# A change to a kernel

A Trainium2 kernel in Tile for eight cores. Each change is traced through the code before it is run; then its result is given, and at the end why.

## The inputs

From the reference program:

~~~python
D_MODEL = 1024
BATCH = 1
SEQ = 512
DEPTH = 1
HEAD_DIM = 64
Q_BLOCK = 128
NORM_EPS = 1e-6
REL_BUCKETS = 32
REL_MAX_DIST = 2048
A_HEADS = 8
A_IDX_HEADS = 4
A_IDX_DIM = 64
A_TOPK_MAX = 256
B_HEADS = 8
B_KV_HEADS = 2
B_GROUP = B_HEADS // B_KV_HEADS
B_CMP_LEN = 32
B_CMP_STRIDE = 16
B_SEL_LEN = 64
B_SEL_TOPK_MAX = 16
B_WINDOW = 512
B_Q_BLOCK = 64
C_GROUPS = ((128, 1), (512, 4), (2048, 16))
C_HEADS_PER_GROUP = 4
C_HEADS = C_HEADS_PER_GROUP * len(C_GROUPS)
C_PAD = 2048
REL_HEADS = A_HEADS + B_HEADS + C_HEADS
D_FF = ((8 * D_MODEL + 3 * 256 - 1) // (3 * 256)) * 256
IN_SIZES = (
    A_HEADS * HEAD_DIM,
    HEAD_DIM,
    HEAD_DIM,
    A_IDX_HEADS * A_IDX_DIM,
    A_IDX_DIM,
    A_IDX_HEADS,
    B_HEADS * HEAD_DIM,
    6 * B_KV_HEADS * HEAD_DIM,
    3 * B_HEADS,
    3 * C_HEADS * HEAD_DIM,
    3 * D_MODEL,
)
IN_TOTAL = sum(IN_SIZES)
kernel_name = "hybrid_dsa_nsa_dilated_gated_block"
_gather_rows = jax.vmap(lambda a, i: a[i])
def setup_float32(seed: int = 0) -> dict:
    key = jax.random.key(0)
    ks = jax.random.split(key, 14)
    def nrm(k, shape, scale):
        return jax.random.normal(k, shape, jnp.float32) * scale
    return {
        "x": nrm(ks[0], (BATCH, SEQ, D_MODEL), 1.0),
        "norm1_g": 1.0 + nrm(ks[1], (DEPTH, D_MODEL), 0.1),
        "norm2_g": 1.0 + nrm(ks[2], (DEPTH, D_MODEL), 0.1),
        "w_in": nrm(ks[3], (DEPTH, D_MODEL, IN_TOTAL), D_MODEL ** -0.5),
        "qk_norm_g": 1.0 + nrm(ks[4], (DEPTH, 6, HEAD_DIM), 0.1),
        "nsa_cmp_pos": nrm(ks[5], (DEPTH, 2, B_CMP_LEN, HEAD_DIM), 0.5),
        "nsa_cmp_w": nrm(ks[6], (DEPTH, 2, B_CMP_LEN, HEAD_DIM, HEAD_DIM), (B_CMP_LEN * HEAD_DIM) ** -0.5),
        "w_branch_a": nrm(ks[7], (DEPTH, A_HEADS * HEAD_DIM, D_MODEL), (A_HEADS * HEAD_DIM) ** -0.5),
        "w_branch_b": nrm(ks[8], (DEPTH, B_HEADS * HEAD_DIM, D_MODEL), (B_HEADS * HEAD_DIM) ** -0.5),
        "w_branch_c": nrm(ks[9], (DEPTH, C_HEADS_PER_GROUP * HEAD_DIM, D_MODEL), (C_HEADS_PER_GROUP * HEAD_DIM) ** -0.5),
        "w_out": nrm(ks[10], (DEPTH, D_MODEL, D_MODEL), D_MODEL ** -0.5),
        "w_ffn_in": nrm(ks[11], (DEPTH, D_MODEL, 2 * D_FF), D_MODEL ** -0.5),
        "w_ffn_out": nrm(ks[12], (DEPTH, D_FF, D_MODEL), D_FF ** -0.5),
        "rel_bias": nrm(ks[13], (REL_BUCKETS, REL_HEADS), 0.5),
    }
def setup_float32(seed=0):
    import zlib
    import numpy as np
    out = dict(_drawn_inputs(seed))
    spreads = {}
    factors = {}
    for name, (base, spread) in spreads.items():
        noise = np.random.default_rng([zlib.crc32(name.encode()), seed]).standard_normal(out[name].shape)
        drawn = base * np.exp(spread * noise) if base else spread * noise
        out[name] = jnp.asarray(drawn.astype(out[name].dtype))
    for name, factor in factors.items():
        out[name] = (out[name] * factor).astype(out[name].dtype)
    return out
def setup_inputs():
    return {k: jnp.asarray(v).astype(jnp.bfloat16) for k, v in setup_float32(0).items()}
~~~

## The kernel

This version passes the check below. Parts that the changes do not touch are left out, as marked.

~~~python
import math
import ml_dtypes
import numpy as np
import concourse.bass as bass
from concourse import mybir
A = mybir.AluOpType
F = mybir.ActivationFunctionType
AX = mybir.AxisListType
BF = mybir.dt.bfloat16
FP = mybir.dt.float32
NEG = -1e30
C8 = ("core_a", "core_b", "hbm")
EPS = 1e-6
NBIS = 13
# ... lines 15 to 23 left out
def _bucket(dist):
    n = np.maximum(dist, 0)
    nf = np.maximum(n, 1).astype(np.float32)
    large = 16 + (np.log(nf / np.float32(16)) / np.float32(math.log(2048 / 16)) * np.float32(16)).astype(np.int32)
    return np.where(n < 16, n, np.minimum(large, 31))
def _onehot(dist, valid):
    oh = np.zeros((33, len(dist)), np.float32)
    for i, (d, v) in enumerate(zip(dist, valid)):
        if v:
            oh[_bucket(np.array(d)), i] = 1.0
# ... lines 34 to 36 left out
def _consts():
    bf = ml_dtypes.bfloat16
    p = np.arange(128)
    ident = np.eye(128)
    flip = ident[:, ::-1]
    blk = (p[:, None] // 64 == p[None, :] // 64) / 64.0
    ones = np.ones((128, 128))
    big = np.zeros((128, 256))
    big[np.arange(64), np.arange(64)] = 1e30
    big[np.arange(64), np.arange(64) + 192] = 1e30
    cm = np.zeros((128, 4, 32))
    for i in range(4):
        t = 128 * i + p
        cm[:, i, :] = np.where(16 * np.arange(32)[None, :] + 31 <= t[:, None], 0.0, NEG)
    cA = np.concatenate([ident, flip, blk, ones, ones, cm.reshape(128, 128), big], 1).astype(bf)
    u = np.arange(640)
    ohab = _onehot(511 - u, 511 - u >= 0)
    u = np.arange(1025)
    ohc0 = _onehot(511 - u, (511 - u >= 0) & (511 - u <= 128))
    u = np.arange(256)
    ohc1 = _onehot(4 * (127 - u), 127 - u >= 0)
    ohc2 = _onehot(4 * (127 - u), (127 - u >= 0) & ((127 - u) % 4 == 0))
    ohs = np.concatenate([ohab, ohc1, ohc2], 1).astype(bf)
    v = np.arange(960)
    im = np.where(v[None, :] - 448 > np.arange(64)[:, None], NEG, 0.0).astype(bf)
    ct = np.zeros((128, 8, 8), np.float32)
    for r in range(8):
        f1 = ((p < 64) & (r == 0)).astype(np.float32)
        f3 = np.full(128, float(r in (3, 5)), np.float32)
        ct[:, r, 0] = f1
        ct[:, r, 1] = f3
        ct[:, r, 2] = 1 - f1 - f3
        ct[:, r, 3] = -0.5 * (f1 + f3)
# ... lines 70 to 76 stand in the diff
    x, out = ins["x"], outs[0]
    w_in = ins["w_in"]
    cA_n, ohs_n, ohc0_n, im_n, ct_n, st_n = _consts()
    cA_d = nc.inline_tensor(cA_n, name="c_a")
    ohs_d = nc.inline_tensor(ohs_n, name="c_ohs")
    ohc0_d = nc.inline_tensor(ohc0_n, name="c_ohc0")
    im_d = nc.inline_tensor(im_n, name="c_im")
    ct_d = nc.inline_tensor(ct_n, name="c_ct")
# ... lines 85 to 90 left out
    with es:
        pool = es.enter_context(tc.sbuf_pool(name="sb", bufs=1))
        rot = es.enter_context(tc.sbuf_pool(name="rot", bufs=2))
        ps = es.enter_context(tc.psum_pool(name="ps", bufs=1))
        BUFS = {"S": 3, "mm": 2, "PT": 2, "O": 1}
        def pst(tag, shape=(128, 512), dt=FP):
            return ps.tile(list(shape), dt, tag=tag, bufs=BUFS[tag], name=tag)
        kvall = pool.tile([128, 8, 512], BF, name="kvall")
        cmpall = pool.tile([128, 8, 32], BF, name="cmpall")
        mc = pool.tile([128, 8, 512], BF, name="mc")
        mskall = mc[0:64]
# ... lines 102 to 108 left out
        every = [kvall, cmpall] + oAB + zall + x2all + ssall + pall + fall
        cc = es.enter_context(tc.collective(
            replica_groups=groups, shared_outs=[e[:] for e in every] + [mskall, oC], sems=16))
        sems = list(cc.sems)
        nsem = [0]
        def exch(dst, src, **kw):
            k = nsem[0]
            nsem[0] += 1
            cc.remote_dma_broadcast_einops(dst, src, remote_sem=sems[k], **kw)
            cc.wait_inc(sems[k], 16, acquire=[dst])
# ... lines 119 to 127 left out
        ident, flip, blk, ones = (cA[:, 128 * i:128 * i + 128] for i in range(4))
# ... lines 129 to 145 left out
        ct = pool.tile([128, 8], FP, name="ct")
# ... lines 147 to 156 left out
        def ld(dst, src, after=None):
# ... lines 158 to 162 left out
            flight.append(i)
            return i
        def wload(dst, off, n, after=None):
            ld(dst, w_in[0, :, bass.ds(off, n)].rearrange("(k p) c -> p k c", p=128), after)
# ... lines 167 to 175 left out
        w_ak = wtile(128, "w_ak")
        wload(w_ak[:, :, 0:64], pid * 64, 64)
        wload(w_ak[:, :, 64:128], jj * 64 + C_K, 64)
# ... lines 179 to 187 left out
        w_bq = wtile(128, "w_bq")
        wload(w_bq[:, :, 0:64], pid * 64 + 964, 64)
# ... lines 190 to 198 left out
        epst = pool.tile([128, 1], FP, name="epst")
        nc.vector.memset(epst[:], EPS)
        def fill(n, tag="O"):
            if n:
                t = pst(tag)
                for _ in range(n):
                    nc.tensor.matmul(t[:], ident, cA[:, 0:512], start=True, stop=True)
        hT = pool.tile([128, 8, 512], BF, name="hT")
        hn = pool.tile([128, 4, 1024], BF, name="hn", tag="big1")
        ss = pool.tile([128, 4, 3], FP, name="ss")
        gall = pool.tile([128, 15], FP, name="gall")
        kvx = pool.tile([128, 544], BF, name="kvx")
        g1f, qkf, g2f = gall[:, 0:8], gall[:, 8:14], gall[:, 14:15]
# ... lines 212 to 218 stand in the diff
            nc.tensor.matmul(gp[:, 8:15], gr[:], ident[0:7, 0:7], start=True, stop=True)
            nc.vector.tensor_copy(gall[:, 8:15], gp[:, 8:15])
            nc.vector.tensor_copy(kvx[:, 512:544], gp[:, 16:48])
        fill(5)
        tlo = [pst("mm" if kk < 2 else "S", (128, 2, 256), BF) for kk in range(4)]
        thi = []
        def stats(i):
            junk = rot.tile([128, 1024], BF, name="junk", tag="ri")
            nc.scalar.activation(junk[:, 0:512], xt[:, i, 0:512], F.Square, accum_out=ss[:, i, 0:1])
            nc.vector.scalar_tensor_tensor(junk[:, 512:], xt[:, i, 512:], 1.0, xt[:, i, 512:], A.mult, A.mult, accum_out=ss[:, i, 1:2])
            nc.vector.tensor_scalar(ss[:, i, 1:2], ss[:, i, 1:2], 1.0 / 1024, EPS, A.mult, A.add)
            nc.scalar.activation(ss[:, i, 2:3], ss[:, i, 0:1], F.Ln, scale=1.0 / 1024, bias=ss[:, i, 1:2])
# ... lines 231 to 237 stand in the diff
            if k // 2 % 2:
                nc.vector.tensor_scalar(d, t, g1f[:, k:k + 1], None, A.mult)
            else:
                nc.scalar.activation(d, t, F.Copy, scale=g1f[:, k:k + 1])
        vrow = pool.tile([5, 2176], BF, name="vrow", tag="b3")
        def vmm(src, n, tag):
            bp = pst(tag)
            nc.tensor.matmul(bp[0:5, 0:n], relc[:], src, start=True, stop=True)
            return bp
# ... lines 247 to 270 stand in the diff
            return hT[:, k, bass.ds(pid * 64, 64)]
        def parity(k):
            return hT[:, k, bass.ds(par, 256, step=2)]
        class Norm:
            def __init__(self, src, dst, gain, n, p0=0, p1=128, expscale=-0.5, perm=False):
                self.__dict__.update(locals())
            def sq_(self):
                p0, p1, n = self.p0, self.p1, self.n
                self.sq = rot.tile([128, 512], BF, name="sq")
                nc.scalar.activation(self.sq[p0:p1, 0:n], self.src, F.Square)
            def ms_(self):
                p0, p1, n = self.p0, self.p1, self.n
                self.ms = pst("PT")
                nc.tensor.matmul(self.ms[p0:p1, 0:n], blk[p0:p1, p0:p1], self.sq[p0:p1, 0:n], start=True, stop=True)
                self.ri = rot.tile([128, 512], FP, name="ri", tag="ri")
                nc.scalar.activation(self.ri[p0:p1, 0:n], self.ms[p0:p1, 0:n], F.Ln, bias=epst[p0:p1])
                nc.scalar.activation(self.ri[p0:p1, 0:n], self.ri[p0:p1, 0:n], F.Exp, scale=self.expscale)
            def out_(self):
                p0, p1, n = self.p0, self.p1, self.n
                def view(a):
                    return a.rearrange("p (v b) -> p b v", b=2) if self.perm else a
                if isinstance(self.dst, tuple):
                    for hh, d in enumerate(self.dst):
                        sl = slice(64 * hh, 64 * hh + 64)
                        nc.vector.scalar_tensor_tensor(d, view(self.src[sl]), self.gain[sl], view(self.ri[sl, 0:n]), A.mult, A.mult)
                else:
                    return nc.vector.scalar_tensor_tensor(self.dst, view(self.src), self.gain, view(self.ri[p0:p1, 0:n]), A.mult, A.mult)
        imask = pool.tile([64, 512], BF, name="imask")
        nc.gpsimd.dma_start(out=imask[:], in_=im_d[:, bass.ds(448 - pid * 64, 512)])
        stc = pool.tile([128, 16], FP, name="stc")
# ... lines 301 to 309 left out
        cmt = pool.tile([128, 32], BF, name="cmt")
        for z_ in (k1z[64:128], q2z[0:64], k2T[0:64], cmt[:]):
            nc.gpsimd.memset(z_, 0.0)
        t1 = pst("mm")
        proj(t1[:], lambda k: w_ik[:, k, :], full)
        vm = [(0, vmm(ohs[:, 0:512], 512, "S"), 512), (512, vmm(ohs[:, 512:1024], 512, "PT"), 512)]
        ikT = pool.tile([128, 512], BF, name="ikT")
        nc.scalar.copy(ikT[:], t1[:])
        for o, bp, n in vm:
            nc.scalar.copy(vrow[:, o:o + n], bp[0:5, 0:n])
# ... lines 320 to 327 left out
        vm = [(1024, vmm(ohs[:, 1024:1152], 128, "S"), 128), (1152, vmm(ohc0[:, 0:512], 512, "S"), 512),
              (1664, vmm(ohc0[:, 512:1024], 512, "O"), 512)]
        iw = pool.tile([64, 4], FP, name="iw")
        nc.vector.tensor_copy(iw[:], iwp[0:64, 0:4])
        dgw = pool.tile([64, 2, 64], BF, name="dgw")
        for p_ in range(2):
            nc.vector.tensor_scalar(dgw[:, p_], ident[0:64, 0:64], iw[:, 2 * p_:2 * p_ + 1], None, A.mult)
# ... lines 335 to 338 left out
        gn = pool.tile([128, 6], FP, name="gn")
        nc.vector.tensor_scalar(gn[:, 0:1], qkf[:, 1:2], ct[:, 0:1], ct[:, 2:3], A.mult, A.add)
        nc.vector.scalar_tensor_tensor(gn[:, 0:1], qkf[:, 3:4], ct[:, 1:2], gn[:, 0:1], A.mult, A.add)
        nc.vector.tensor_scalar(gn[:, 2:3], qkf[:, 4:5], 0.125, None, A.mult)
        nc.vector.tensor_scalar(gn[0:64, 3:4], qkf[0:64, 0:1], 0.125, None, A.mult)
        nc.vector.tensor_copy(gn[64:128, 3:4], qkf[64:128, 5:6])
        nc.vector.tensor_copy(gn[0:64, 4:5], qkf[0:64, 5:6])
        nc.vector.tensor_copy(gn[64:128, 4:5], gn[64:128, 2:3])
        nc.vector.tensor_tensor(gn[:, 1:2], qkf[:, 2:3], ct[:, 4:5], A.mult)
        nc.vector.tensor_scalar(gn[:, 5:6], qkf[:, 3:4], 1.0, ct[:, 5:6], A.subtract, A.mult)
        nc.vector.tensor_scalar(gn[:, 5:6], gn[:, 5:6], 1.0, None, A.add)
        nc.gpsimd.tensor_copy(w_bq[:, :, 64:128], w_bq[:, :, 0:64])
        def skew(dst, row, off, step, n):
            nc.gpsimd.dma_start(out=dst, in_=bass.AP(tensor=scr, offset=row * 2176 + off, ap=[[step, 128], [1, n]]))
# ... lines 353 to 355 left out
        tbC12 = pool.tile([128, 256], BF, name="tbC12")
        for b in range(2):
            skew(tbC0[:, b, :], 2, 1152 + 2 - 2 * b, 4, 512)
        skew(tbC12[:, 0:128], 3, 640, 1, 128)
        skew(tbC12[:, 128:256], 4, 896, 1, 128)
        skew(tbB[:], 1, 0, 1, 512)
        skew(tbA[:], 0, 0, 1, 512)
        t0 = pst("mm")
        proj(t0[:], lambda k: w_t0[:, k, :], full)
        N0 = Norm(t0[:], kvx[:, 0:512], gn[:, 0:1], 512, expscale=ct[:, 3:4])
        sps = [pst("S"), pst("S"), pst("S"), pst("O")]
        for p_ in range(2):
            for e in range(2):
                r_ = slice(64 * e, 64 * e + 64)
                nc.tensor.matmul(sps[2 * p_ + e][0:64, :], iqT[r_, 64 * p_:64 * p_ + 64], ikT[r_, :], start=True, stop=True)
        N0.sq_()
        rls = [rot.tile([64, 512], BF, name="rl", bufs=4) for _ in range(4)]
        for p_ in range(2):
# ... lines 374 to 386 stand in the diff
        nc.scalar.copy(sraw[:], scp[0:64, :])
        bs = pool.tile([64, 8], FP, name="bs")
        jk = pool.tile([64, 512], BF, name="jk")
        sc = pool.tile([64, 512], BF, name="sc")
# ... lines 391 to 401 stand in the diff
        bops = []
        for it in range(NBIS):
# ... lines 404 to 427 stand in the diff
            wload(w_mix[:, :, m, :], pid * 128 + 4572 + 1024 * m, 128, kv_done)
        w_ab = pool.tile([128, 8, 128], BF, name="w_ab")
        ld(w_ab[0:64], ins["w_branch_a"][0].rearrange("(r p) c -> p r c", p=64))
        ld(w_ab[64:128], ins["w_branch_b"][0].rearrange("(r p) c -> p r c", p=64))
        w_c = pool.tile([128, 4, 128], BF, name="w_c")
        ld(w_c[64:128], ins["w_branch_c"][0].rearrange("(r p) c -> p r c", p=64))
        w_o = pool.tile([128, 8, 128], BF, name="w_o")
# ... lines 435 to 447 left out
        bqT = pool.tile([128, 512], BF, name="bqT")
        NA = Norm(ak[:], aqk[:], gn[:, 3:4], 512)
        NA.sq_()
        p1 = pst("S")
        proj(p1[:, 0:256], lambda k: w_p1[:, k, :], parity)
        N1 = Norm(p1[:, 0:256], q10T[:], gn[:, 2:3], 256, perm=True)
        N1.sq_()
        NA.ms_()
        p2 = pst("S")
        proj(p2[:, 0:256], lambda k: w_p2[:, k, :], parity)
        N2 = Norm(p2[:, 0:256], (k1z[0:64], q2z[64:128]), gn[:, 4:5], 256, perm=True)
        N2.sq_()
        N1.ms_()
        bstep(4)
        NA.out_()
        p3 = pst("S")
        proj(p3[:, 0:256], lambda k: w_k2[:, k, :], parity)
        N3 = Norm(p3[64:128, 0:256], k2T[64:128], qkf[64:128, 5:6], 256, 64, 128, perm=True)
        N3.sq_()
# ... lines 467 to 479 stand in the diff
                r_ = slice(64 * g, 64 * g + 64)
# ... lines 481 to 518 stand in the diff
        nc.vector.reciprocal(bg[:], bg[:])
        vab = pool.tile([128, 4, 3, 64], BF, name="vab")
        vc = pool.tile([32, 64], BF, name="vc")
        gates = pool.tile([128, 3, 512], BF, name="gates")
        ocT = pool.tile([64, 2, 128], BF, name="ocT")
        oab = [pool.tile([128, 256], BF, name=f"oab{h}") for h in range(2)]
        class Unit:
            def __init__(self, qk, o, joint=False, gates=None, pre=None, first=True, last=True, post=None, eng=nc.vector):
                self.__dict__.update(locals())
            def s1(self):
                self.banks = self.qk()
            def s2(self):
                nm = self.nm = rot.tile([128, 8], FP, name="nm", bufs=5)
                n_ = 0
                for bank, ent in self.banks:
                    w = ent[0][1]
                    bstep()
                    nc.vector.tensor_reduce(nm[:, n_:n_ + len(ent)], bank.rearrange("p (e w) -> p e w", w=w), AX.X, A.max, negate=True)
                    n_ += len(ent)
                if self.joint:
                    nc.vector.tensor_tensor(nm[:, 0:1], nm[:, 0:1], nm[:, 1:2], A.min)
                n_ = 0
                self.P = []
                for bank, ent in self.banks:
                    P = rot.tile([128, 512], BF, name="P", bufs=4)
                    for c, w, vs in ent:
                        m = 0 if self.joint else n_
                        nc.scalar.activation(P[:, c:c + w], bank[:, c:c + w], F.Exp, bias=nm[:, m:m + 1], accum_out=nm[:, 4 + n_:5 + n_])
                        n_ += 1
                    self.P.append(P)
            def s2b(self):
                nm = self.nm
                n_ = sum(len(ent) for _, ent in self.banks)
                if self.joint:
                    nc.vector.tensor_tensor(nm[:, 4:5], nm[:, 4:5], nm[:, 5:6], A.add)
                    n_ = 1
                bstep()
                nc.vector.reciprocal(nm[:, 4:4 + n_], nm[:, 4:4 + n_])
                bstep()
                self.dg = []
                for m in range(n_):
                    dg = rot.tile([128, 128], BF, name="dg", bufs=4)
                    if self.gates is None:
                        self.eng.tensor_scalar(dg[:], ident, nm[:, 4 + m:5 + m], None, A.mult)
                    else:
                        self.eng.tensor_scalar(dg[:], ident, nm[:, 4 + m:5 + m], self.gates[m], A.mult, A.mult)
                    self.dg.append(dg)
            def s3(self):
                self.pts = []
                n_ = 0
                for P, (bank, ent) in zip(self.P, self.banks):
                    pt = pst("PT")
                    tot = 0
                    for c, w, vs in ent:
                        for s_ in range(c // 128, (c + w) // 128):
                            nc.tensor.matmul(pt[:, 128 * s_:128 * s_ + 128], P[:, 128 * s_:128 * s_ + 128],
                                             self.dg[0 if self.joint else n_][:], start=True, stop=True)
                        n_ += 1
                        tot = c + w
                    pts = rot.tile([128, 512], BF, name="pts", bufs=4)
                    nc.scalar.copy(pts[:, 0:tot], pt[:, 0:tot])
                    self.pts.append(pts)
            def s4(self):
                o = self.o()
                mms = list(self.pre) if self.pre else []
                for pts, (bank, ent) in zip(self.pts, self.banks):
                    for c, w, vs in ent:
                        for s_ in range(w // 128):
                            mms.append((vs(s_), pts[:, c + 128 * s_:c + 128 * s_ + 128]))
                for n_, (l_, r_) in enumerate(mms):
                    nc.tensor.matmul(o, l_, r_, start=(self.first and n_ == 0), stop=(self.last and n_ == len(mms) - 1))
                if self.post:
                    self.post(o)
        otile = [None]
        def oslot(rows, fresh):
            def get():
                if fresh:
                    otile[0] = pst("O")
# ... lines 597 to 612 stand in the diff
            W = 128 * (i + 1)
            def f():
                sp = pst("S")
                for e, n_ in enumerate(ns):
                    d = sp[:, W * e:W * e + W]
                    nc.tensor.matmul(d, flip, tbB[:, 512 - W:512], start=True, stop=False)
                    nc.tensor.matmul(d, q, kvall[:, 1 + 2 * n_, 0:W], start=False, stop=True)
                return [(sp[:, 0:W * len(ns)], [(W * e, W, lambda s, n_=n_: vab[:, s, n_, :]) for e, n_ in enumerate(ns)])]
# ... lines 621 to 623 left out
        cmn = pool.tile([128, 8], FP, name="cmn")
        def cmp1():
            sp = pst("S")
            for i in range(4):
                d = sp[:, 32 * i:32 * i + 31]
                nc.tensor.matmul(d, ident, cmask[:, i, 0:31], start=True, stop=False)
                nc.tensor.matmul(d, bqT[:, 128 * i:128 * i + 128], cmpall[:, 1, 0:31], start=False, stop=True)
# ... lines 631 to 633 left out
            for i in range(4):
                nc.scalar.activation(cmP[:, i, 0:31], spv[:, i, :], F.Exp, bias=cmn[:, i:i + 1], accum_out=cmn[:, 4 + i:5 + i])
        def cmp2():
# ... lines 637 to 639 left out
            for i in range(4):
                dg = rot.tile([128, 128], BF, name="dg", bufs=4)
                nc.vector.tensor_scalar(dg[:], ident, cmn[:, 4 + i:5 + i], bg[:, i, 0:1], A.mult, A.mult)
                nc.tensor.matmul(pt[0:31, 128 * i:128 * i + 128], cmP[:, i, 0:31], dg[:], start=True, stop=True)
            nc.scalar.copy(cmp_pts[0:31].rearrange("p i t -> p (i t)"), pt[0:31, :])
        def qkA(i):
            W = 128 * (i + 1)
            def f():
                sp = pst("S")
                nc.tensor.matmul(sp[:, 0:W], flip, tbA[:, 512 - W:512], start=True, stop=False)
                if i:
                    nc.tensor.matmul(sp[:, 0:W], big[0:64, 0:128], mskall[:, 2 * i, 0:W], start=False, stop=False)
                    nc.tensor.matmul(sp[:, 0:W], big[0:64, 128:256], mskall[:, 2 * i + 1, 0:W], start=False, stop=False)
# ... lines 653 to 655 left out
        def postC(b):
            def f(o):
                nc.scalar.copy(ocT[:, b, :], o)
                if b == 1:
                    exch(oC, ocT[:].rearrange("p b v -> p (b v)"), repeat="R p f -> S p R f")
            return f
        def postAB(i, rows, send):
            def f(o):
                nc.scalar.copy(oab[i // 2][rows, 128 * (i % 2):128 * (i % 2) + 128], o)
                if send:
                    exch(oAB[i // 2][:], oab[i // 2][:], repeat="R p f -> S p R f")
            return f
        def unitsB(i):
            pre = [(vc[0:31, :], cmp_pts[0:31, i, :])]
            post = postAB(i, H, False)
            if i < 2:
                return [Unit(qkB(i, (1, 2)), oslot(H, True), gates=[bg[:, i, 1:2], bg[:, i, 2:3]], pre=pre, post=post, eng=nc.gpsimd)]
            return [Unit(qkB(i, (1,)), oslot(H, True), gates=[bg[:, i, 1:2]], pre=pre, last=False),
                    Unit(qkB(i, (2,)), oslot(H, False), gates=[bg[:, i, 2:3]], first=False, post=post)]
        def unitA(i):
            return [Unit(qkA(i), oslot(L, True), post=postAB(i, L, i % 2 == 1))]
        def mix(m):
# ... lines 678 to 685 stand in the diff
            nc.tensor.matmul(vt[0:31, 0:64], cmpall[:, 2, 0:31], selg[:], start=True, stop=True)
            nc.vector.tensor_copy(vc[0:31, :], vt[0:31, 0:64])
            for half in range(2):
                vt = pst("mm")
                for ii in range(2):
                    i = 2 * half + ii
                    for n_, (slot, sel) in enumerate(((0, ident[:, 64:128]), (4, selg[:]), (6, selg[:]))):
                        o_ = (ii * 3 + n_) * 64
# ... lines 694 to 697 left out
        def branch(h):
            def f():
                yc = pst("mm")
                for pi in range(2):
                    dst = yc[:, 256:512].rearrange("p (v b q) -> p q b v", b=2, q=2)[:, pi]
                    for j in range(4):
                        nc.tensor.matmul(dst, w_c[64:128, j, :],
                                         oC[:, 2 * j + pi, :].rearrange("p (b v) -> p b v", b=2)[:, :, 64 * h:64 * h + 64],
                                         start=(j == 0), stop=(j == 3))
                ya = pst("mm")
                for r in range(8):
                    nc.tensor.matmul(yc[:, 0:256], w_ab[64:128, r, :], oAB[h][64:128, r, :], start=(r == 0), stop=(r == 7))
                    nc.tensor.matmul(ya[:, 0:256], w_ab[0:64, r, :], oAB[h][0:64, r, :], start=(r == 0), stop=(r == 7))
                ybox[h] = (yc, ya)
            return f
        ybox = {}
        def branch2(h):
            def f():
                yc, ya = ybox[h]
                zt = rot.tile([128, 3, 256], BF, name="zt")
                c = slice(256 * h, 256 * h + 256)
                nc.vector.tensor_tensor(zt[:, 1:3, :], yc[:].rearrange("p (m t) -> p m t", m=2), gates[:, 1:3, c], A.mult)
                nc.vector.tensor_tensor(zt[:, 0, :], ya[:, 0:256], gates[:, 0, c], A.mult)
                nc.vector.tensor_tensor(zt[:, 1, :], zt[:, 1, :], zt[:, 2, :], A.add)
                nc.vector.tensor_tensor(zt[:, 0, :], zt[:, 0, :], zt[:, 1, :], A.add)
                exch(zall[h][:], zt[:, 0, :], repeat="R p f -> S p R f")
            return f
        def wout(h):
            def f():
                c = slice(256 * h, 256 * h + 256)
                x2p = pst("mm")
                for r in range(8):
                    nc.tensor.matmul(x2p[:, 0:256], w_o[:, r, :], zall[h][:, r, :], start=(r == 0), stop=False)
                for i in range(2):
                    nc.tensor.matmul(x2p[:, 128 * i:128 * i + 128], xs[:, 2 * h + i, :], ident, start=False, stop=(i == 1))
                nc.vector.tensor_scalar(x2g[:, c], x2p[:, 0:256], g2f, None, A.mult)
                exch(x2all[h][:], x2g[:, c], repeat="R p f -> S p R f")
                sq2 = rot.tile([128, 256], BF, name="sq2")
                nc.scalar.activation(sq2[:], x2p[:, 0:256], F.Square)
                nc.scalar.copy(x2b[:, c], x2p[:, 0:256])
                ssp = pst("mm")
                nc.tensor.matmul(ssp[0:1, 0:256], ones[:, 0:1], sq2[:], start=True, stop=True)
                ssr = rot.tile([1, 512], BF, name="ssr")
                nc.vector.tensor_copy(ssr[:, 0:256], ssp[0:1, 0:256])
                nc.vector.tensor_tensor(ssr[:, 256:512], ssp[0:1, 0:256], ssr[:, 0:256], A.subtract)
                exch(ssall[h][:], ssr[:], repeat="R p f -> S (R p) f")
            return f
        r2 = [pool.tile([128, 256], FP, name=f"r2_{h}", tag=f"b{4 + h}") for h in range(2)]
        act = [pool.tile([128, 3, 256], BF, name=f"act{h}", tag=("b3", "act1")[h]) for h in range(2)]
        def scale2(h):
            rp = pst("O")
            for n_ in range(2):
                nc.tensor.matmul(rp[:, 0:256], ones[0:8, :], ssall[h][:, 256 * n_:256 * n_ + 256], start=(n_ == 0), stop=(n_ == 1))
            nc.scalar.activation(r2[h][:], rp[:, 0:256], F.Ln, scale=1.0 / 1024, bias=epst[:])
            nc.scalar.activation(r2[h][:], r2[h][:], F.Exp, scale=-0.5)
        def ffn_in(h, m):
            mw = 128 if m < 2 else 96
            gu = pst("S")
            for u in range(2):
                for k in range(8):
                    nc.tensor.matmul(gu[0:mw, 256 * u:256 * u + 256], w_fi[:, k, 352 * u + 128 * m:352 * u + 128 * m + mw],
                                     x2all[h][:, k, :], start=(k == 0), stop=(k == 7))
            return gu
        def ffn_act(h, m, gu):
            mw = 128 if m < 2 else 96
            ga = rot.tile([128, 2, 256], BF, name="ga")
            for u in range(2):
                nc.vector.tensor_tensor(ga[0:mw, u, :], gu[0:mw, 256 * u:256 * u + 256], r2[h][0:mw], A.mult)
            sg = rot.tile([128, 256], BF, name="sg")
            nc.scalar.activation(sg[0:mw], ga[0:mw, 0, :], F.Silu)
            nc.vector.tensor_tensor(act[h][0:mw, m, :], sg[0:mw], ga[0:mw, 1, :], A.mult)
        def ffn_out(h):
            part = pool.tile([128, 8, 256], BF, name=f"part{h}", tag=f"part{h}")
            for s2_ in range(4):
                fp = pst("mm" if s2_ % 2 else "PT")
                for q_ in range(2):
                    s_ = 2 * s2_ + q_
                    for m in range(3):
                        mw = 128 if m < 2 else 96
                        nc.tensor.matmul(fp[:, 256 * q_:256 * q_ + 256], w_fo[0:mw, m, 128 * s_:128 * s_ + 128], act[h][0:mw, m, :],
                                         start=(m == 0), stop=(m == 2))
                d = part[:, 2 * s2_:2 * s2_ + 2, :].rearrange("p s f -> p (s f)")
                if s2_ % 2:
                    nc.vector.tensor_copy(d, fp[:])
                else:
                    nc.scalar.copy(d, fp[:])
            exch(pall[h][:], part[:], rearrange="R p S f -> S p R f")
        def final(h):
            fin = rot.tile([128, 2, 128], BF, name="fin")
            fps = pst("mm")
            for a in range(2):
                dst = fps[:, 128 * a:128 * a + 128]
                nc.tensor.matmul(dst, x2b[:, 256 * h + 128 * a:256 * h + 128 * a + 128], ident, start=True, stop=False)
                for r in range(8):
                    nc.tensor.matmul(dst, pall[h][:, r, 128 * a:128 * a + 128], ident, start=False, stop=(r == 7))
            nc.vector.tensor_copy(fin[:].rearrange("p a d -> p (a d)"), fps[:, 0:256])
            exch(fall[h][:], fin[:], repeat="R p a d -> S p a R d")
        def store(h):
# ... lines 796 to 811 stand in the diff
                U[n + 3].s1()
            if 0 <= n + 2 < NU:
                U[n + 2].s2()
            if 0 <= n < NU:
                U[n].s3()
            for f in hooks.get(n, []):
                f()
            if 0 <= n + 1 < NU:
# ... lines 820 to 848 stand in the diff
~~~

## The check

Each version is built for the chip and then run in the instruction-level simulator with its race detector on. The run must end, and the outputs must be finite and agree with the reference within bounds. A version can fail by a data race, a semaphore race, a deadlock, NaN or inf, wrong values, a read of memory that it has not written, or a refusal by the build. The simulator fills memory that was never written with NaN and refuses most reads of bytes that still belong to an earlier tile. Tile gives a tile its slot at its first write; tiles of one tag take their slots in the order in which the code first writes them, while other ready work may be reordered; a deadlock over slots is found when the kernel is built.

## Change 1, to the kernel above

~~~diff
--- before.py
+++ after.py
@@ -70,7 +70,7 @@
         ct[:, r, 4] = (p // 64 == r // 4) / 8.0
         ct[:, r, 5] = float(r == 1)
         ct[:, r, 6] = -0.5 * float(r == 1)
-    steps = np.broadcast_to(2.0 ** -(np.arange(16) + 1.0), (128, 16)).astype(np.float32).copy()
+    steps = np.broadcast_to(1.02 * 2.0 ** -(np.arange(16) + 1.0), (128, 16)).astype(np.float32).copy()
     return cA, ohs, ohc0.astype(bf), im, ct.reshape(128, 64), steps
 def kernel(tc, ins, outs):
     nc = tc.nc
@@ -212,7 +212,7 @@
         def small1():
             gp = pst("PT")
             nc.tensor.matmul(gp[:, 0:8], gr1[:], ident[0:8, 0:8], start=True, stop=True)
-            nc.vector.tensor_copy(gall[:, 0:8], gp[:, 0:8])
+            return lambda: nc.vector.tensor_copy(gall[:, 0:8], gp[:, 0:8])
         def small2():
             gp = pst("PT")
             nc.tensor.matmul(gp[:, 16:48], posn[:], ident[0:32, 0:32], start=True, stop=True)
@@ -231,7 +231,11 @@
             nc.scalar.activation(ss[:, i, 2:3], ss[:, i, 2:3], F.Exp, scale=-0.5)
         def hnorm(i):
             nc.vector.tensor_scalar(hn[:, i, :], xt[:, i, :], ss[:, i, 2:3], None, A.mult)
-            for k in range(8):
+            if i < 2:
+                htr(i)
+        KO = (0, 2, 1, 3, 4, 6, 5, 7)
+        def htr(i):
+            for k in KO:
                 nc.tensor.transpose((tlo, thi)[i // 2][k // 2][:, k % 2, 128 * (i % 2):128 * (i % 2) + 128], hn[:, i, 128 * k:128 * k + 128], ident)
         def hevac(k, z):
             d, t = hT[:, k, 256 * z:256 * z + 256], (tlo, thi)[z][k // 2][:, k % 2, :]
@@ -247,24 +251,24 @@
         stats(0)
         stats(1)
         hnorm(0)
-        fill(2)
+        fill(1)
         stats(2)
         hnorm(1)
-        small1()
-        fill(1)
+        copy1 = small1()
         stats(3)
+        hnorm(2)
+        copy1()
         thi.extend(pst(t_, (128, 2, 256), BF) for t_ in ("S", "PT", "PT", "O"))
-        hnorm(2)
-        for k in (0, 2, 1):
+        htr(2)
+        hnorm(3)
+        htr(3)
+        for k in KO:
             hevac(k, 0)
-        hnorm(3)
-        for k in (3, 4, 6, 5, 7):
-            hevac(k, 0)
-        for k in (0, 2, 1, 3, 4, 6, 5, 7):
+        for k in KO:
             hevac(k, 1)
-        def proj(dst, w, rhs_of_k, ks=range(8)):
-            for k in ks:
-                nc.tensor.matmul(dst, w(k), rhs_of_k(k), start=(k == 0), stop=(k == 7))
+        def proj(dst, w, rhs_of_k, lo_=0, hi_=8):
+            for n_ in range(lo_, hi_):
+                nc.tensor.matmul(dst, w(KO[n_]), rhs_of_k(KO[n_]), start=(n_ == 0), stop=(n_ == 7))
         def full(k):
             return hT[:, k, :]
         def mine(k):
@@ -374,13 +378,13 @@
             nc.scalar.activation(rls[2 * p_][:], sps[2 * p_][0:64, :], F.Relu)
             nc.vector.tensor_scalar(rls[2 * p_ + 1][:], sps[2 * p_ + 1][0:64, :], 0.0, iw[:, 2 * p_ + 1:2 * p_ + 2], A.max, A.mult)
         ak = pst("mm")
-        proj(ak[:], lambda k: w_ak[:, k, :], full, range(0, 1))
+        proj(ak[:], lambda k: w_ak[:, k, :], full, 0, 1)
         N0.ms_()
-        proj(ak[:], lambda k: w_ak[:, k, :], full, range(1, 6))
+        proj(ak[:], lambda k: w_ak[:, k, :], full, 1, 6)
         scp = pst("O")
         for n_, h in enumerate((0, 1, 2, 3)):
             nc.tensor.matmul(scp[0:64, :], dgw[:, h // 2] if h % 2 == 0 else ident[0:64, 0:64], rls[h][:], start=(n_ == 0), stop=(n_ == 3))
-        proj(ak[:], lambda k: w_ak[:, k, :], full, range(6, 8))
+        proj(ak[:], lambda k: w_ak[:, k, :], full, 6, 8)
         kv_done = N0.out_()
         exch(kvall[:], kvx[:, 0:512], repeat="R p f -> S p R f")
         sraw = pool.tile([64, 512], BF, name="sraw")
@@ -391,11 +395,10 @@
         st = pool.tile([64, 16], FP, name="st")
         cand = bs[:, 3:4]
         def bis0():
+            nc.gpsimd.tensor_tensor(sc[:], sraw[:], imask[:], A.add)
             nc.vector.tensor_scalar(jk[:], sraw[:], 0.0, None, A.add, A.max, accum_out=bs[:, 0:1])
             nc.vector.tensor_scalar(jk[:], sraw[:], 0.0, None, A.add, A.min, accum_out=bs[:, 1:2])
-            nc.vector.tensor_tensor(sc[:], sraw[:], imask[:], A.add)
-            nc.vector.tensor_tensor(bs[:, 2:3], bs[:, 0:1], bs[:, 1:2], A.subtract)
-            nc.vector.tensor_scalar(bs[:, 2:3], bs[:, 2:3], 1.02, 1e-30, A.mult, A.add)
+            nc.vector.tensor_scalar(bs[:, 2:3], bs[:, 0:1], bs[:, 1:2], 1e-30, A.subtract, A.add)
             nc.vector.tensor_scalar(st[:], stc[0:64, :], bs[:, 2:3], None, A.mult)
             nc.vector.tensor_tensor(cand, bs[:, 1:2], st[:, 0:1], A.add)
         v = nc.vector
@@ -404,24 +407,23 @@
             bops.append(lambda: v.tensor_scalar(jk[:], sc[:], cand, 0.0, A.is_ge, A.add, accum_out=bs[:, 4:5]))
             bops.append(lambda: v.tensor_scalar(bs[:, 5:6], bs[:, 4:5], 128.0, 0.5, A.is_ge, A.subtract))
             bops.append(lambda it=it: v.scalar_tensor_tensor(cand, bs[:, 5:6], st[:, it:it + 1], cand, A.mult, A.add))
+        gehi = pool.tile([64, 512], BF, name="gehi")
+        tie = pool.tile([64, 512], BF, name="tie")
+        cum = pool.tile([64, 512], FP, name="cum", tag="b4")
+        msk = pool.tile([64, 512], BF, name="msk")
+        bops.append(lambda: v.tensor_tensor(bs[:, 6:7], cand, st[:, NBIS:NBIS + 1], A.add))
+        bops.append(lambda: v.tensor_tensor(bs[:, 7:8], cand, st[:, NBIS:NBIS + 1], A.subtract))
+        bops.append(lambda: v.tensor_scalar(gehi[:], sc[:], bs[:, 6:7], 0.0, A.is_ge, A.add, accum_out=bs[:, 4:5]))
+        bops.append(lambda: v.tensor_scalar(tie[:], sc[:], bs[:, 7:8], None, A.is_ge))
+        bops.append(lambda: v.tensor_tensor(tie[:], tie[:], gehi[:], A.subtract))
+        bops.append(lambda: v.tensor_tensor_scan(cum[:], tie[:], tie[:], bs[:, 4:5], A.add, A.max))
+        bops.append(lambda: v.scalar_tensor_tensor(tie[:], cum[:], 128.5, tie[:], A.is_le, A.mult))
+        bops.append(lambda: v.scalar_tensor_tensor(msk[:], gehi[:], 1.0, tie[:], A.subtract, A.add))
         def bstep(n=1):
             for _ in range(min(n, len(bops))):
                 bops.pop(0)()
-        def bisend():
-            bstep(99)
-            nc.vector.tensor_tensor(bs[:, 6:7], cand, st[:, NBIS:NBIS + 1], A.add)
-            nc.vector.tensor_tensor(bs[:, 7:8], cand, st[:, NBIS:NBIS + 1], A.subtract)
-            gehi = pool.tile([64, 512], BF, name="gehi")
-            tie = pool.tile([64, 512], BF, name="tie")
-            cum = pool.tile([64, 512], FP, name="cum", tag="b4")
-            nc.vector.tensor_scalar(gehi[:], sc[:], bs[:, 6:7], 0.0, A.is_ge, A.add, accum_out=bs[:, 4:5])
-            nc.vector.tensor_scalar(tie[:], sc[:], bs[:, 7:8], None, A.is_ge)
-            nc.vector.tensor_tensor(tie[:], tie[:], gehi[:], A.subtract)
-            nc.vector.tensor_tensor_scan(cum[:], tie[:], tie[:], bs[:, 4:5], A.add, A.max)
-            nc.vector.scalar_tensor_tensor(tie[:], cum[:], 128.5, tie[:], A.is_le, A.mult)
-            msk = pool.tile([64, 512], BF, name="msk")
-            nc.vector.scalar_tensor_tensor(msk[:], gehi[:], 1.0, tie[:], A.subtract, A.add)
-            return msk
+                if not bops:
+                    exch(mskall, msk[:], repeat="R p f -> S p R f")
         bis0()
         w_mix = pool.tile([128, 8, 3, 128], BF, name="w_mix")
         for m in range(3):
@@ -467,13 +469,6 @@
         N2.ms_()
         bstep(3)
         N1.out_()
-        bq = pst("mm")
-        proj(bq[:], lambda k: w_bq[:, k, :], full)
-        NB = Norm(bq[:], bqT[:], gn[:, 1:2], 512)
-        NB.sq_()
-        N3.ms_()
-        bstep(2)
-        N2.out_()
         cps = [pst("O"), pst("PT")]
         for l in range(32):
             for g in range(2):
@@ -481,38 +476,44 @@
                 nc.tensor.matmul(cps[g][r_, 0:33], wcm[r_, l, :], kvx[r_, bass.ds(l, 33, step=16)], start=(l == 0), stop=(l == 31))
         cmc = pool.tile([128, 1], FP, name="cmc")
         cmf = pool.tile([128, 32], FP, name="cmf")
-        NB.ms_()
+        for g in range(2):
+            r_ = slice(64 * g, 64 * g + 64)
+            nc.scalar.copy(cmc[r_], cps[g][r_, 32:33])
+            nc.scalar.activation(cmf[r_, 0:31], cps[g][r_, 0:31], F.Identity, bias=cmc[r_])
+        NC = Norm(cmf[:, 0:31], cmt[:, 0:31], gn[:, 5:6], 31, expscale=ct[:, 6:7])
+        NC.sq_()
+        N3.ms_()
+        bstep(2)
+        N2.out_()
+        bq = pst("mm")
+        proj(bq[:], lambda k: w_bq[:, k, :], full)
+        NB = Norm(bq[:], bqT[:], gn[:, 1:2], 512)
+        NC.ms_()
         bstep(2)
         N3.out_()
+        NB.sq_()
         v0 = pool.tile([128, 4, 64], BF, name="v0")
         bg = pool.tile([128, 4, 3], FP, name="bg")
         vp = pst("S")
         for i in range(4):
             for k in range(8):
                 nc.tensor.matmul(vp[:, 128 * i:128 * i + 67], hT[:, k, 128 * i:128 * i + 128], w_v0[:, k, 0:67], start=(k == 0), stop=(k == 7))
-        for g in range(2):
-            r_ = slice(64 * g, 64 * g + 64)
-            nc.scalar.copy(cmc[r_], cps[g][r_, 32:33])
-            nc.scalar.activation(cmf[r_, 0:31], cps[g][r_, 0:31], F.Identity, bias=cmc[r_])
-        NC = Norm(cmf[:, 0:31], cmt[:, 0:31], gn[:, 5:6], 31, expscale=ct[:, 6:7])
-        NC.sq_()
-        bstep(3)
-        NB.out_()
+            if i == 0:
+                NB.ms_()
+        bstep()
+        NC.out_()
+        exch(cmpall[:], cmt[:], repeat="R p f -> S p R f")
         vpv = vp[:].rearrange("p (i c) -> p i c", i=4)
         v12 = pool.tile([128, 2, 128], BF, name="v12")
         vq = pst("S")
         for b in range(2):
             for k in range(8):
                 nc.tensor.matmul(vq[:, 128 * b:128 * b + 128], hT[:, k, bass.ds(par + 2 * b, 128, step=4)], w_v12[:, k, :], start=(k == 0), stop=(k == 7))
-            if b == 0:
-                NC.ms_()
         nc.scalar.copy(v0[:], vpv[:, :, 0:64])
         nc.scalar.activation(bg[:], vpv[:, :, 64:67], F.Exp, scale=-1.0)
         bstep(2)
-        NC.out_()
-        exch(cmpall[:], cmt[:], repeat="R p f -> S p R f")
+        NB.out_()
         nc.scalar.copy(v12[:].rearrange("p b c -> p (b c)"), vq[:, 0:256])
-        nc.scalar.preload_act_table_set("exp_and_others")
         bstep()
         nc.vector.tensor_scalar(bg[:], bg[:], 1.0, None, A.add)
         bstep()
@@ -597,16 +598,19 @@
                 return otile[0][rows, 0:128]
             return get
         L, H = slice(0, 64), slice(64, 128)
+        cshare = []
         def qkC(b):
             def f():
                 s0 = pst("S")
                 nc.tensor.matmul(s0[:], flip, tbC0[:, b, :], start=True, stop=False)
                 nc.tensor.matmul(s0[:], q10T[64:128, b, :], k0T[64:128, :], start=False, stop=True)
-                s1 = pst("S")
-                nc.tensor.matmul(s1[:, 0:256], flip, tbC12[:], start=True, stop=False)
+                if b == 0:
+                    cshare.append(pst("S"))
+                s1 = cshare[0][:, 256 * b:256 * b + 256]
+                nc.tensor.matmul(s1, flip, tbC12[:], start=True, stop=False)
                 nc.tensor.matmul(s1[:, 0:128], q10T[:, b, :], k1z[:, b, :], start=False, stop=False)
                 nc.tensor.matmul(s1[:, 128:256], q2z[:, b, :], k2T[:, b, :], start=False, stop=True)
-                return [(s0[:], [(0, 512, lambda s: v0[:, s, :])]), (s1[:, 0:256], [(0, 256, lambda s: v12[:, b, 64 * s:64 * s + 64])])]
+                return [(s0[:], [(0, 512, lambda s: v0[:, s, :])]), (s1, [(0, 256, lambda s: v12[:, b, 64 * s:64 * s + 64])])]
             return f
         def qkB(i, ns):
             q = bqT[:, 128 * i:128 * i + 128]
@@ -678,8 +682,9 @@
             def f():
                 mp = pst("mm")
                 proj(mp[:], lambda k: w_mix[:, k, m, :], full)
-                nc.scalar.activation(gates[:, m, :], mp[:], F.Tanh, scale=0.5)
-                nc.gpsimd.tensor_scalar(gates[:, m, :], gates[:, m, :], 0.5, 0.5, A.mult, A.add)
+                ge = rot.tile([128, 512], FP, name="ge", tag="ri")
+                nc.scalar.activation(ge[:], mp[:], F.Exp, scale=-1.0)
+                nc.gpsimd.tensor_scalar(gates[:, m, :], ge[:], 1.0, -1.0, A.add, A.pow)
             return f
         def values():
             vt = pst("mm")
@@ -796,16 +801,12 @@
             for a in range(2):
                 (nc.sync if a == 0 else nc.scalar).dma_start(
                     out=out[0, 256 * h + 128 * a:256 * h + 128 * a + 128, :], in_=fall[h][:, a].rearrange("p r d -> p (r d)"))
-        mskbox = []
-        def finish_mask():
-            msk = bisend()
-            exch(mskall, msk[:], repeat="R p f -> S p R f")
         U = [Unit(qkC(b), oslot(L, True), joint=True, post=postC(b), eng=nc.gpsimd) for b in range(2)]
-        U += unitsB(0) + unitsB(1)
-        U += unitA(0) + unitA(1)
-        U += unitsB(2) + unitsB(3) + unitA(2) + unitA(3)
-        hooks = {-3: [mix(0), mix(1)], -2: [mix(2)], -1: [values], 0: [cmp1], 1: [cmp2, finish_mask],
-                 9: [branch(0)], 10: [branch2(0)]}
+        for i in range(4):
+            U += unitsB(i)
+        for i in range(4):
+            U += unitA(i)
+        hooks = {-2: [mix(0)], -1: [mix(1)], 0: [mix(2)], 1: [values, cmp1], 2: [cmp2], 5: [lambda: bstep(99)]}
         NU = len(U)
         for n in range(-3, NU + 1):
             if 0 <= n + 3 < NU:
@@ -820,29 +821,35 @@
                 U[n + 1].s2b()
             if 0 <= n - 1 < NU:
                 U[n - 1].s4()
-        nc.scalar.preload_act_table_set("natural_log_exp_and_others")
+        branch(0)()
+        branch2(0)()
+        fill(3)
+        branch(1)()
+        branch2(1)()
+        fill(3)
         wout(0)()
+        fill(3)
+        wout(1)()
         scale2(0)
         nc.scalar.preload_act_table(F.Silu)
         g_ = [ffn_in(0, 0), ffn_in(0, 1)]
         ffn_act(0, 0, g_[0])
-        branch(1)()
-        branch2(1)()
         g_.append(ffn_in(0, 2))
         ffn_act(0, 1, g_[1])
         ffn_act(0, 2, g_[2])
-        wout(1)()
-        ffn_out(0)
         nc.scalar.preload_act_table_set("natural_log_exp_and_others")
         scale2(1)
         nc.scalar.preload_act_table(F.Silu)
-        g_ = [ffn_in(1, 0), ffn_in(1, 1)]
+        g_ = [ffn_in(1, 0)]
+        ffn_out(0)
+        g_.append(ffn_in(1, 1))
         ffn_act(1, 0, g_[0])
         g_.append(ffn_in(1, 2))
         ffn_act(1, 1, g_[1])
+        ffn_act(1, 2, g_[2])
         final(0)
-        ffn_act(1, 2, g_[2])
+        ffn_out(1)
         store(0)
-        ffn_out(1)
+        fill(5)
         final(1)
         store(1)
~~~

### Trace

1. The hunks, in order.
   - `steps` gains the factor 1.02.
   - `small1` returns its evacuation as a lambda.
   - Transposes move into `htr`, in order `KO`. `hnorm(2)` and `hnorm(3)` no longer transpose. Evacuations come after all transposes. `proj` walks `KO` by position.
   - `ak` slices become 0-1, 1-6, 6-8.
   - `bis0` puts `sc` on GpSimd and shortens the range arithmetic. The mask tail joins `bops`, and `bstep` sends the mask when the list empties.
   - The compression block moves before `bq`, and `NB` moves later. One activation-table preload goes.
   - `qkC` packs both small score blocks into one S bank through `cshare`.
   - `mix` uses Exp and a GpSimd `A.pow`, with `ge` in tag `ri`.
   - Units run C, C, B (6), A (4), with new hooks. The tail is reordered, with `fill` calls.

2. Does the head run out of PSUM? The tags give S 3, mm 2, PT 2, O 1, which is 8 banks. `tlo` takes mm, mm, S, S; `thi` takes S, PT, PT, O. All eight are live before the first `hevac`. `gp` of `small1` holds a PT slot until `copy1()`, which stands before `htr(2)`. The O tile of `fill(1)` has no reader. `KO` = 0, 2, 1, 3, 4, 6, 5, 7 first writes tiles 0, 1, 2, 3 in the order of the tags. All slots are obtainable, and `g1f` is written before the first `hevac`.

3. Are hn rows ready for `htr`? `hnorm(2)` follows `stats(2)` and precedes `htr(2)`; `hnorm(3)` precedes `htr(3)`. Every 256-column half of each hT chunk gets both transposes before `hevac(k, z)`. Ready.

4. Does `proj` still open and close each group once? Position 0 gives `start`, position 7 gives `stop`. For `ak`, positions 0, then 1-5, then 6-7 cover all eight chunks; weights and data both use `KO[n_]`. The groups between them (`N0.ms_`, `scp`) use PT and O banks, so no `start` clears the bits of `ak`. Callers in left-out lines cannot be seen.

5. Is the bisection range the same? Before, st was (1.02·range + 1e-30)·2^-(i+1); now it is (range + 1e-30)·1.02·2^-(i+1). Equal to rounding. The new `tensor_scalar` takes a `[64,1]` fp32 pointer and an immediate, which VectorE accepts. `sc` is an SBUF-only GpSimd op on bf16 tiles, with no PSUM operand.

6. When does the mask leave? `bops` holds 13·3 + 8 = 47 entries. The printed calls before the units pop 4+3+2+2+1+2+1+1 = 16. Unit 0's `s2` brings 18; n=-1 gives 2+2, so 22; n=0 gives 3, so 25; n=1 to n=4 give 3 each, so 37; n=5 pops one in `U[7].s2`, then the hook `bstep(99)` pops the rest. Left-out lines might pop a few more, only making this earlier. `if not bops` is true only after the last pop, and a later `bstep` loops zero times, so one exchange is sent. The first mask reader is `qkA(1)` = U[9], whose `s1` runs at n=6; U[8] has i=0 and skips it. The write precedes the read.

7. Does the exchange count exceed `sems=16`? Exchanges: kvall, cmpall, mask, oC, oAB two, zall two, x2all two, ssall two, pall two, fall two: 16. Each takes a fresh `sems[k]`, and every core emits the same order, so reordering leaves no shared semaphore.

8. Do the moved norms break the two-slot rotations? `sq` order: NA, N1, N2, N3, NC, NB. NC reuses N2's slot after `N2.ms_`; NB reuses N3's after `N3.ms_`. `ri` order: N3 follows `N1.out_`, NC follows `N2.out_`, NB follows `N3.out_`. PT: `cps[1]` is read by the `cmf` activations before N3, NC and NB take PT. O: `scp` was copied to `sraw` earlier. S: `vp` needs p1 free (`N1.out_`), `vq` needs p2 free (`N2.out_`). All releases are written ahead of their takers. `NC.out_` precedes the `cmpall` exchange.

9. Does the shared bank corrupt C? For b=0, columns 0:256 get `start=True`, then two additions. For b=1 the `start=True` on 256:512 clears the whole bank's bits, as the Trainium skill's PSUM page says, but not data. Group 0 is already complete in U[0].s1 at n=-3; U[1].s1 is at n=-2. The groups open one after another, so no addition is lost. U[0].s2 reads columns 0:256 after U[1] writes the other half; Tile serializes two engines on one bank within a tensor.

10. Do S slots deadlock? Tiles: s0(0), cshare, s0(1), then U[2]'s `sp` at n=-1, taking s0(0) after U[0].s2 at n=-2. U[3] at n=0 takes a bank freed by U[1].s2 at n=-1. `cmp1` at n=1 meets U[4]'s tile, with U[2] and U[3] already through `s2`. Enough.

11. P has four slots: U[0] and U[1] fill them, and U[2].s2 stands before U[0].s3 at n=0. Can U[0].s3 proceed? Its matmuls need P and `dg` of U[0], with PT banks free, and nothing from U[2]. The scheduler can run that ready work and free the slot. No cycle.

12. Are vab, vc and cmp_pts in time? `values` is at n=1, `cmp2` at n=2; U[2].s4 is at n=3. `cmp1` writes `cmn` at n=1. The O tile of U[4] (n=5) continues in U[5] (n=6); the n=5 hook takes no O, so `otile` stands. The pair U[6] and U[7] behaves likewise.

13. Is the gate right? (1 + exp(-x))^-1 is the sigmoid, equal to 0.5·tanh(x/2)+0.5. `ge` is fp32 [128,512], 2 KiB, as other `ri` tiles. The base exceeds 1, so no NaN arises. GpSimd reads SBUF only. The Trainium skill does not say whether GpSimd takes `pow`; this is a residual risk.

14. The tail: `branch(h)` holds both mm banks until `branch2(h)` reads them. `oAB[0]` is sent at U[9].s4 and `oAB[1]` at U[11].s4, n=12, before `branch(0)`. `r2[0]` in b4 follows `cum`. ffn_in(1,0) takes the S bank freed by `ffn_act(0, 0)`. `ffn_out(1)` comes after all three `ffn_act(1, ·)`. Silu loads stand before each activation pass, and the natural-log set precedes `scale2(1)`. Before `scale2(0)` no preload is needed for a right result: a table load is placed ahead of any activation that needs one.

15. Weighing: no step ended in a fault. The riskiest new access is `cshare[0]`, closed by the order U[0].s1 then U[1].s1. The `pow` on GpSimd and the left-out `proj` callers keep some doubt. The forecast is a pass.

Verdict before the run: it passes the check (chance of passing: 79 in 100).

### Result

The version was refused by the build.

~~~text
AssertionError: tensor_scalar on nc.gpsimd: op0=add and op1=pow must each be one of bypass, add, subtract, mult, max, min, is_equal, is_gt, is_ge, is_le, is_lt, the Pool engine's TENSOR_SCALAR op set (neuron-cc: NCC_IXCG966 "Instruction engine check failed (Pool)"; a bit-vector op pair is a Vector-engine-only form there, NCC_IBIR766). not_equal and the bit-vector ops run on nc.vector.tensor_scalar; divide, pow, mod and abs_max on neither engine's tensor_scalar
~~~

## Trying a fix

The message names a `tensor_scalar` on `nc.gpsimd` with op0=add and op1=pow. The only such call printed is in `mix`: `nc.gpsimd.tensor_scalar(gates[:, m, :], ge[:], 1.0, -1.0, A.add, A.pow)`, a line of this change. Step 13 proved its arithmetic and left the operation as a residual risk; the build closes it. `add` is in the Pool set and `pow` is not, and the message excludes `pow` from VectorE's `tensor_scalar` too, so changing the engine alone cannot help. A repair has to supply 1/(1 + exp(-x)) by a permitted operation. The add and the narrowing to bf16 can stay on GpSimd; `nc.vector.reciprocal`, already used in place on fp32 `bg`, supplies the inverse. No other printed line uses `A.pow`.

~~~diff
--- before.py
+++ after.py
@@ -685,5 +685,7 @@
                 ge = rot.tile([128, 512], FP, name="ge", tag="ri")
                 nc.scalar.activation(ge[:], mp[:], F.Exp, scale=-1.0)
-                nc.gpsimd.tensor_scalar(gates[:, m, :], ge[:], 1.0, -1.0, A.add, A.pow)
+                nc.gpsimd.tensor_scalar(ge[:], ge[:], 1.0, None, A.add)
+                nc.vector.reciprocal(ge[:], ge[:])
+                nc.gpsimd.tensor_copy(gates[:, m, :], ge[:])
             return f
         def values():
~~~

The three operations are an add that the Pool set lists, a reciprocal form already printed, and a copy, all in SBUF. They give the sigmoid with the same single rounding to bf16, and no tile or byte is added. `ge` keeps its `ri` slot until the copy; two slots serve the three gates in turn, with no cycle. The refusal stopped the build early, so a slot deadlock or a fault in a left-out line could still show. Chance of passing: 82 in 100.

The patched version passed the check.

The run confirms that the build accepts the split gate and that the outputs agree with the reference; the patched version was not run on a chip. The patch cures the fault for the check and mends the only printed `A.pow`. It gives up the single GpSimd instruction: the inverse now runs on VectorE between two GpSimd operations. Whether `nc.vector.reciprocal` could write the bf16 `gates` directly was not tried.

## Why change 1 failed

The rule is the message's: each op of a GpSimd `tensor_scalar` must be in the Pool set, and pow is not. The build applies it to the instruction's form, whatever the data. The line that the change replaced, `nc.gpsimd.tensor_scalar(gates[:, m, :], gates[:, m, :], 0.5, 0.5, A.mult, A.add)`, used two listed ops, so the earlier kernel met no such refusal there.

On a chip. The build refuses this version, so no program exists and nothing reaches a chip.

The trace in hindsight. Step 13 went wrong. It checked the arithmetic and that GpSimd stays in SBUF, then left the support for `pow` as "a residual risk", and step 15 kept some doubt but still forecast a pass. The diff showed that pow was new to this instruction: the removed line used only `A.mult, A.add`, and no other printed GpSimd call uses pow. An op new to that engine in the printed kernel deserved the weight of a likely refusal. The message gives the exact set.

Step 15's claim that no step ended in a fault rests on passing over that risk, and the shared bank it named as riskiest was not what failed: the patched version keeps `cshare` and passes. Step 1 says that one activation-table preload goes, but the diff removes two: `exp_and_others` before the units and the first `natural_log_exp_and_others` of the tail. Neither bears on the refusal. The count of 47 entries in `bops` in step 6 and of 16 exchanges in step 7 hold on recounting.

To carry over. When a change gives a GpSimd `tensor_scalar` a new op, check each of op0 and op1 against the Pool op set in the message; pow is outside it, and VectorE's `tensor_scalar` does not take it either, so an inverse needs another instruction, such as `nc.vector.reciprocal`.
